# A change to a kernel

A Trainium2 kernel in raw Bass. Each change is traced through the code before it is run; then its result is given, and at the end why.

## The inputs

From the reference program:

~~~python
D_MODEL = 1024
BATCH = 1
SEQ = 256
DEPTH = 1
CHUNK = 64
EPS = 1e-6
ATTN_HEAD_DIM = 64
ATTN_WIDTH = D_MODEL // 2
ATTN_HEADS = ATTN_WIDTH // ATTN_HEAD_DIM
LEFT_CHUNKS = 8
BAND = (LEFT_CHUNKS + 1) * CHUNK
REL_CLIP = 128
N_REL = 2 * REL_CLIP + 1
DN_HEAD_DIM = 128
DN_WIDTH = D_MODEL - ATTN_WIDTH
DN_HEADS = DN_WIDTH // DN_HEAD_DIM
CONV_WIDTH = 4
MIX_WIDTH = ATTN_WIDTH + DN_WIDTH
IN_PROJ_WIDTH = 3 * ATTN_WIDTH + 4 * DN_WIDTH + 2 * DN_HEADS
PEER_HEADS = 8
PEER_KEY_DIM = 256
PEER_HALF = PEER_KEY_DIM // 2
N_KEYS = 128
N_EXPERTS = N_KEYS * N_KEYS
PEER_TOPK = 16
PEER_BLOCK = 128
HG_HEADS = 8
HG_DK = 128
HG_DV = 128
HG_KEY_WIDTH = HG_HEADS * HG_DK
HG_WIDTH = HG_HEADS * HG_DV
SB_HEADS = 16
SB_DH = 64
SB_WIDTH = SB_HEADS * SB_DH
SB_BLOCK = 128
FF_HIDDEN = (8 * D_MODEL + 3 * 256 - 1) // (3 * 256) * 256
IN_SPLITS = (HG_KEY_WIDTH, HG_KEY_WIDTH, HG_WIDTH, HG_WIDTH, SB_WIDTH, SB_WIDTH, SB_WIDTH, D_MODEL, D_MODEL)
IN_WIDTH = sum(IN_SPLITS)
def setup_inputs(seed=0):
    out = dict(first_inputs(seed))
    for name, value in second_inputs(seed + 1).items():
        if name != "x":
            out[name + "_2"] = value
    return out
def setup_inputs(seed=0):
    import zlib
    import numpy as np
    out = dict(_drawn_inputs(seed))
    spreads = {}
    factors = {'norm1_gain': 5.356,
     'attn_q_gain': 8.0,
     'attn_k_gain': 8.0,
     'attn_out_gain': 23.629,
     'dn_a_log': 3.118,
     'dn_out_gain': 7.685,
     'norm2_gain': 10.959,
     'peer_query_gain': 13.057,
     'norm1_gain_2': 3.928,
     'hg_out_norm_2': 107.8,
     'sb_q_norm_2': 40.235,
     'sb_k_norm_2': 36.854,
     'norm2_gain_2': 14.806}
    for name, (base, spread) in spreads.items():
        noise = np.random.default_rng([zlib.crc32(name.encode()), seed]).standard_normal(out[name].shape)
        drawn = base * np.exp(spread * noise) if base else spread * noise
        out[name] = jnp.asarray(drawn.astype(out[name].dtype))
    for name, factor in factors.items():
        out[name] = (out[name] * factor).astype(out[name].dtype)
    return out
~~~

## The kernel

This version passes the check below. Parts that the changes do not touch are left out, as marked.

~~~python
from contextlib import ExitStack
import concourse.bass as bass
from concourse import mybir
F32 = mybir.dt.float32
F32R = mybir.dt.float32r
U32 = mybir.dt.uint32
ALU = mybir.AluOpType
ACT = mybir.ActivationFunctionType
AX = mybir.AxisListType.X
P = 128
D = 1024
KT = D // P
S = 256
TT = S // P
EPS = 1e-6
NEG = -1e30
SLOTS = 4
SLOT = 2048
# ... lines 19 to 21 left out
O_CONST = 0
# ... lines 23 to 27 left out
O_RING = O_W_LO + BUFFERS * UNIT
O_R = O_RING + SLOTS * SLOT
O_PICKS = O_R + P * S
O_ONE = O_PICKS + 3 * S + 640
O_ST = O_ONE + 2048
# ... lines 33 to 37 left out
    def add(self, count, source, cols, turned=False):
# ... lines 39 to 53 left out
        start, _, source, cols, _, _, _ = seg
# ... lines 55 to 80 left out
    def __init__(self, eng, sem, done=0):
        self.eng, self.sem, self.done = eng, sem, done
# ... lines 83 to 86 left out
class Pieces:
# ... lines 88 to 91 left out
    def __getitem__(self, key):
        _, k, tokens = key
        return self.piece(k)[:, k if k < 2 else (k + 2) % 4, tokens]
def build(nc, A, out):
    with ExitStack() as ctx:
        lead = ctx.enter_context(nc.sbuf_tensor("lead", [P, O_R], F32))
        mem = ctx.enter_context(nc.sbuf_tensor("mem", [P, WORDS - O_R], F32))
        mem_base = nc.sbuf_base - 4 * WORDS
        ps = ctx.enter_context(nc.psum_tensor("ps", [P, 8, 512], F32))
# ... lines 101 to 107 stand in the diff
        def lasting_sem(name):
            return ctx.enter_context(nc.semaphore(name))
        def sem(name):
            stage_sems.append(nc.alloc_semaphore(name))
            return stage_sems[-1]
# ... lines 113 to 116 left out
        def at(off, *shape):
            n = 1
            for s in shape:
                n *= s
            v = lead[:, off:off + n] if off < O_R else mem[:, off - O_R:off - O_R + n]
            if len(shape) == 2:
                v = v.rearrange("p (a b) -> p a b", b=shape[1])
            elif len(shape) == 3:
                v = v.rearrange("p (a b c) -> p a b c", b=shape[1], c=shape[2])
            return v
        def wide(ap, n):
            return ap.unsqueeze(2).to_broadcast([ap.shape[0], ap.shape[1], n])
# ... lines 129 to 135 left out
        iota = at(O_CONST + 896, P)
        zeros = at(O_CONST + 1024, P)
        eps = at(O_CONST + 1152, 1)
        tiny = at(O_CONST + 1160, 160)
# ... lines 140 to 156 left out
        landed = [lasting_sem(f"landed{i}") for i in range(SLOTS)]
        hi_ready, lo_ready = lasting_sem("hi_ready"), lasting_sem("lo_ready")
        unit_used, mod_used = lasting_sem("unit_used"), lasting_sem("mod_tile_used")
# ... lines 160 to 200 left out
        def split_hi(act, n, g, u, rounds):
# ... lines 202 to 204 left out
            act.copy(w_hi[g % BUFFERS], st.words(n, u * UNIT, UNIT)).then_inc(hi_ready, 1)
        def split_lo(dve, n, g, u, rounds):
            dve.wait_ge(hi_ready, rounds * (UPC * SLOTS) + (g + 1))
            dve.tensor_tensor(w_lo[g % BUFFERS], st.words(n, u * UNIT, UNIT), w_hi[g % BUFFERS].bitcast(F32),
                              ALU.subtract).then_inc(lo_ready, 1)
# ... lines 210 to 216 left out
        def product_group(pe, c, g, rounds, kind, left, norm=None):
            for k in range(KT):
# ... lines 219 to 222 left out
                if kind == "t":
                    for tt in range(TT):
                        ts = slice(tt * P, (tt + 1) * P)
# ... lines 226 to 269 left out
        def transposes(pe, pairs):
            for o, i in pairs:
                last = pe.transpose(o, i, ident[0:i.shape[0], 0:i.shape[0]])
            return last
        def turn_rows(pe, rows, s_t, b0=0):
# ... lines 275 to 278 left out
        def turned_hi(act, s_t, s_hi, b0=0, o_hi=O_X_HI):
# ... lines 280 to 305 left out
        O_B = O_A + TT * D
# ... lines 307 to 357 left out
        def norm_roots(act, rows, src, s_sq, s_src=None):
# ... lines 359 to 366 left out
        class Norm:
# ... lines 368 to 372 left out
            def inverse(self, dve):
# ... lines 374 to 433 left out
        class Turn:
# ... lines 435 to 437 left out
            def inverse(self, dve):
# ... lines 439 to 443 left out
            def pair(self, v, q):
# ... lines 445 to 458 left out
        HA, DA = 8, 64
# ... lines 460 to 463 left out
        O_BT = O_B + 4096 + 6144
# ... lines 465 to 483 left out
        heads = lambda tt, first: p1[:, tt, first * DA:(first + HA) * DA].rearrange("p (h d) -> p h d", d=DA)
        with nc.Block() as block:
# ... lines 486 to 502 left out
            def _(pool):
# ... lines 504 to 507 left out
                for m, op, fill, base, pattern, mult in (
# ... lines 509 to 511 left out
                    step(pool.affine_select(out=m, in_=m, compare_op=op, fill=fill, base=base,
                                            pattern=[[pattern, P]], channel_multiplier=mult))
                pool.iota(iota, pattern=[[1, P]], base=0, channel_multiplier=0,
                          allow_small_or_imprecise_dtypes=True).then_inc(s_const, 1)
# ... lines 516 to 747 left out
        def level_masks(pool, masks, levels, sem_steps, flip):
            step = Steps(pool, sem_steps)
            step(pool.memset(masks, 0.0))
            for i in range(levels):
# ... lines 752 to 755 left out
                step(pool.affine_select(out=v, in_=v, compare_op=ALU.is_ge, fill=0.0, base=-lo,
                                        pattern=[[-2 * s_, P // (2 * s_)], [0, s_]], channel_multiplier=1))
                step(pool.affine_select(out=v, in_=v, compare_op=ALU.is_ge, fill=0.0, base=lo + s_ - 1,
                                        pattern=[[2 * s_, P // (2 * s_)], [0, s_]], channel_multiplier=-1))
# ... lines 760 to 783 left out
        s_tr, s_ev_v, s_ev_a, s_sc, s_diff, s_exp, s_pt, s_ptv, s_o, s_osq, s_ostd, s_dv = (
# ... lines 785 to 788 left out
        s_gpre, s_ge, s_gl, s_g, s_gcm, s_ln, s_root = (sem("dn_" + n) for n in (
            "gate_sum", "gate_exp", "gate_ln", "gate", "cumulated", "norm_ln", "norm_roots"))
        with nc.Block() as block:
# ... lines 792 to 805 left out
            def _(dve):
# ... lines 807 to 817 left out
                for half in range(2):
                    hs = slice(half * 4, half * 4 + 4)
# ... lines 820 to 842 left out
                dve.tensor_copy(g_wide, wide(g_, P)).then_inc(s_g, 1)
                dve.wait_ge(s_ge, 3)
# ... lines 845 to 848 left out
                dve.tensor_tensor(fit, strict_low.unsqueeze(1).to_broadcast([P, U, P]), wide(beta_, P), ALU.mult).then_inc(s_fit, 1)
# ... lines 850 to 863 left out
            def _(act):
# ... lines 865 to 871 left out
                act.activation(tmp_, tmp_, ACT.Exp, scale=-1.0).then_inc(s_ge, 1)
                act.wait_ge(s_par_dn, 32)
                act.activation(dn_par[:, 8:12], dn_par[:, 0:4], ACT.Exp).then_inc(s_ge, 1)
                act.activation(by_tile(beta_), ab[:, :, 0, :], ACT.Exp, scale=-1.0).then_inc(s_ge, 1)
# ... lines 876 to 888 left out
                act.wait_ge(s_ge, 1)
                act.activation(tmp_, tmp_, ACT.Ln, bias=1.0).then_inc(s_gl, 1)
                for i in range(2):
                    act.wait_ge(s_ssum, i + 1)
                    act.activation(qk_roots[:, i, :], psf[:, 2560:3584], ACT.Ln, bias=eps).then_inc(s_ln, 1)
                for i in range(2):
                    act.wait_ge(s_ln, i + 1)
                    act.activation(qk_roots[:, i, :], qk_roots[:, i, :], ACT.Exp, scale=-0.5).then_inc(s_root, 1)
# ... lines 897 to 900 left out
            def _(pe):
# ... lines 902 to 910 left out
                def products(half):
                    def product(n, second):
                        hd = 4 * half + n
                        rows = slice(hd % 2 * DA, hd % 2 * DA + DA)
# ... lines 915 to 944 left out
                for b in range(6):
# ... lines 946 to 951 left out
                    transposes(pe, [(ps[:, prob_bank[b], j * P:(j + 1) * P],
                                     prob[:, (4 * b + j) // 3, (4 * b + j) % 3 * P:(4 * b + j) % 3 * P + P])
                                    for j in range(4)]).then_inc(s_pt, 1)
# ... lines 955 to 969 left out
                for u in range(U):
                    mm = pe.matmul(psf[:, 2560 + u * P:2560 + (u + 1) * P], g_wide[:, u, :], upper, start=True, stop=True)
# ... lines 972 to 975 left out
        T, TI = (at(O_C + 2 * 1024 + i * 512, U, HP) for i in range(2))
# ... lines 977 to 982 left out
        kdec = at(O_X_LO + 512, HD, P)
        assert O_C + 8 * 1024 <= WORDS
# ... lines 985 to 990 stand in the diff
        with nc.Block() as block:
            @block.sync
# ... lines 993 to 997 left out
                load_fills(sp, PE_SUMS[0] + FILLS + 1, PE_SUMS[1] + FILLS)
            @block.gpsimd
# ... lines 1000 to 1005 stand in the diff
            @block.scalar
            def _(act):
                act.activation(eg_, gc_, ACT.Exp).then_inc(s_gexp, 1)
                act.activation(qgT, gcB[:, HD:U, :], ACT.Exp).then_inc(s_gexp, 1)
                act.wait_ge(s_diff, 2)
                act.activation(Dm, Dm, ACT.Exp).then_inc(s_dexp, 1)
                act.activation(DT, DT, ACT.Exp).then_inc(s_dexp, 1)
                act.activation(egk_[:, 0:HD], egk_[:, 0:HD], ACT.Exp).then_inc(s_gexp, 1)
                act.wait_ge(s_tk, 1)
                act.wait_ge(s_beg, 1)
                kt = psf[:, 2048:3072].rearrange("p (u t) -> p u t", t=P)
# ... lines 1017 to 1022 left out
            def _(dve):
# ... lines 1024 to 1045 left out
                dve.tensor_tensor(AT, psf[:, 1024:2048].rearrange("p (u t) -> p u t", t=P), DT, ALU.mult).then_inc(s_L, 1)
            @block.tensor
            def _(pe):
                for b in range(2):
# ... lines 1050 to 1054 left out
                    if b == 0:
                        transposes(pe, [(psf[:, 2048 + u * P:2048 + (u + 1) * P],
# ... lines 1057 to 1067 left out
        (s_u, s_ue, s_uT, s_w, s_wT, s_st, s_ste, s_wS, s_vn, s_o, s_oe, s_std, s_dv) = (sem("delta_" + n) for n in (
            "u", "u0_copied", "u1_copied", "w", "w_copied", "state", "state_copied", "w_state", "v_new", "out",
            "out_sums", "out_std", "steps"))
        with nc.Block() as block:
# ... lines 1072 to 1077 stand in the diff
                    if i == 4:
                        pool.wait_ge(s_T, 2)
                    elif i > 4:
                        pool.wait_ge(s_xp, 2 * (i - 4))
                    pool.tensor_tensor(Cm[i % 4], L, lev[:, i:i + 1, 0:HP].to_broadcast([P, U, HP]), ALU.mult)\
                        .then_inc(s_C, 1)
                pool.wait_ge(s_gain_dn, 16)
                for tt in range(TT):
                    z3 = zsil[:, tt, :].rearrange("p (h d) -> p h d", d=P)
                    one = pool.tensor_tensor(z3, z3, dn_gain.unsqueeze(1).to_broadcast([P, HD, P]), ALU.mult)
                one.then_inc(s_gz, 1)
            @block.tensor
            def _(pe):
                def blocks(bank, u, left, right):
                    for rows, _ in ends:
                        mm = pe.matmul(ps[rows, bank, u % 4 * HP:(u % 4 + 1) * HP], left[rows, :], right[rows, :],
# ... lines 1094 to 1137 left out
                mm.then_inc(s_st, 1)
# ... lines 1139 to 1160 left out
            def _(act):
                act.activation(conv[:, 8:12, :], conv[:, 8:12, :], ACT.Silu).then_inc(s_silu, 1)
                act.copy(gate_row, ps[:, 7, :]).then_inc(s_silu, 1)
                for i in range(1, 6):
                    for a in range(2):
# ... lines 1166 to 1168 left out
                        act.copy(XC[:, 4 * a:4 * a + 4, :], ps[:, a, 0:256].rearrange("p (u t) -> p u t", t=HP)).then_inc(s_xe, 1)
                    if i == 1:
                        for tt in range(TT):
                            act.activation(at(O_C + 8 * 1024 + 128, 512), mix[:, tt, 0:512], ACT.Square,
                                           accum_out=tiny[:, 128 + tt:129 + tt]).then_inc(s_osq, 1)
                            act.wait_ge(s_osq, tt + 1)
                        act.activation(tiny[:, 130:132], tiny[:, 128:130], ACT.Sqrt, bias=eps, scale=1.0 / 512).then_inc(s_ostd, 1)
# ... lines 1176 to 1182 left out
                act.copy(XL[0:HP, :, :], ps[0:HP, 0, :].rearrange("p (u t) -> p u t", t=HP)).then_inc(s_xe, 1)
                for rows, cols in ends:
                    act.copy(TI_all[rows, :, cols], TI[rows, :, :]).then_inc(s_diag, 1)
                act.wait_ge(s_w, 1)
                act.copy(wT, ps[:, 2, :].rearrange("p (u t) -> p u t", t=P)).then_inc(s_wT, 1)
                act.wait_ge(s_st, 1)
                act.copy(state, ps[:, 3, :].rearrange("p (u t) -> p u t", t=P)).then_inc(s_ste, 1)
# ... lines 1190 to 1203 left out
            def _(dve):
                step = Steps(dve, s_dv)
                for i in range(6):
                    for a in range(2):
# ... lines 1208 to 1214 left out
                        dve.tensor_tensor(v, v, half_columns(ps[:, 4 + a, 0:256], i, 1), ALU.subtract).then_inc(s_T, 1)
# ... lines 1216 to 1237 left out
                dve.tensor_tensor(vnew[:, HD:U, :], vnew[:, HD:U, :], ps[:, 4, :].rearrange("p (u t) -> p u t", t=P),
                                  ALU.subtract).then_inc(s_vn, 1)
# ... lines 1240 to 1309 left out
        def product_rows(tt, j=0):
# ... lines 1311 to 1337 left out
        NH, KD, NK, TOP = 8, 256, 128, 16
        acts = at(O_R, P, S)
        CLEAR = 83
        O_Q = O_R + CLEAR * S
        qT = at(O_Q - 2 * NH * S, 2 * NH, S)
        qrows = at(O_Q, TT, NH * KD)
        score = at(O_Q, TT * 2 * NH, NK)
        O_K = O_Q + TT * NH * KD
# ... lines 1346 to 1348 left out
        O_V = O_K + 768
        best = at(O_V, TT * 2 * NH, TOP)
        best_at = at(O_V + 512, TT * 2 * NH, TOP)
        best_ix = at(O_V + 1024, TT * 2 * NH, TOP)
        picked = at(O_V + 1536, TT * NH, TOP)
        picked_at = at(O_V + 1792, TT * NH, TOP)
        O_M = O_V + 2048
        cand = at(O_M, TT * NH, TOP * TOP)
# ... lines 1357 to 1363 stand in the diff
                "qT_dve", "qT_act", "scores", "scores_dve", "scores_act", "steps"))
        norm2 = Norm("norm2", h, x, norm_scale, norm_shift, at(O_P1, KT, S))
        with nc.Block() as block:
# ... lines 1367 to 1370 left out
            def _(sp):
                sp.dma_start(x_spill, at(O_R, TT * D)).then_inc(s_sp, 16)
                sp.dma_start(keys[:, 0, :], A["peer_sub_keys_1"][0]).then_inc(s_ld, 16)
                sp.dma_start(keys[:, 1, :], A["peer_sub_keys_2"][0]).then_inc(s_ld, 16)
                sp.dma_start(q_gain, A["peer_query_gain"].to_broadcast([P, KD])).then_inc(s_ld, 16)
# ... lines 1376 to 1378 left out
            def _(pe):
# ... lines 1380 to 1389 left out
                for b in range(8):
# ... lines 1391 to 1397 left out
                    transposes(pe, [(ps[:, b, (u % 2) * S + tt * P:(u % 2) * S + (tt + 1) * P],
                                     qrows[:, tt, u * P:(u + 1) * P])
                                    for u in (2 * b, 2 * b + 1) for tt in range(TT)]).then_inc(s_t, 1)
# ... lines 1401 to 1410 left out
            def _(dve):
# ... lines 1412 to 1433 left out
                for b in range(0, 8, 2):
                    dve.wait_ge(s_t, b + 1)
                    dve.tensor_copy(qT[:, 2 * b:2 * b + 2, :], ps[:, b, :].rearrange("p (a t) -> p a t", t=S)).then_inc(s_tv, 1)
                for b in range(0, 8, 2):
                    dve.wait_ge(s_sc, b + 1)
                    dve.tensor_copy(score[:, 4 * b:4 * b + 4, :], ps[:, b, :].rearrange("p (a t) -> p a t", t=P)).then_inc(s_scv, 1)
            @block.scalar
            def _(act):
                def roots(c):
                    act.wait_ge(s_qa, c + 1)
                    act.wait_ge(s_qv, c + 1)
                    for i in range(4):
                        tt, hd, n = i // 2, 2 * c + i % 2, 4 * c + i
                        act.activation(at(O_Q - 4096 + n * KD, KD), qrows[:, tt, hd * KD:(hd + 1) * KD], ACT.Square,
                                       accum_out=tiny[:, n:n + 1]).then_inc(s_sq, 1)
                    act.wait_ge(s_sq, 4 * c + 4)
                    act.activation(tiny[:, 32 + 4 * c:36 + 4 * c], tiny[:, 4 * c:4 * c + 4], ACT.Sqrt, bias=eps,
# ... lines 1451 to 1455 left out
                split_groups(act, split_hi, 4, n_query, 4, lambda c: act.copy(
                    qrows[:, 1, c * 512:(c + 1) * 512], ps[:, c % 2 * 4 + 1, :]).then_inc(s_qa, 1), beside, AHEAD)
                roots(3)
                for b in range(1, 8, 2):
                    act.wait_ge(s_t, b + 1)
                    act.copy(qT[:, 2 * b:2 * b + 2, :], ps[:, b, :].rearrange("p (a t) -> p a t", t=S)).then_inc(s_ta, 1)
                for b in range(1, 8, 2):
                    act.wait_ge(s_sc, b + 1)
# ... lines 1464 to 1481 stand in the diff
        (s_xsum, s_xsq, s_ld, s_rd0, s_rd1, s_pr, s_ah, s_al, s_rows, s_udv) = (sem("up_" + n) for n in (
            "x_rows", "x_squares", "x_loaded", "acts_loaded0", "acts_loaded1", "weights", "weights_hi", "weights_lo",
            "rows_done", "steps"))
        s_rd = (s_rd0, s_rd1)
        s_late, s_gate, s_gt, s_gtc, s_grow = (sem(n) for n in (
            "late_tiles_loaded", "gate_column", "gate_turned", "gate_turned_out", "gate2_row"))
        x_back = at(O_R + TT * D, TT, D)
        got = [at(o, 1024) for o in (O_ONE, O_ST)]
        UG = P // 4
        expert_sems = retired()
        a_hi, a_lo = ([atr(first, 1024)] + [atr(rest + q % 2 * 1024, 1024) for q in range(1, UG)]
                      for first, rest in ((O_ONE + 1024, O_X_HI), (O_PICKS, O_X_LO)))
        with nc.Block() as block:
# ... lines 1495 to 1500 stand in the diff
            def _(sp):
                st.issue(sp, n_up[0] + 24)
                sp.wait_ge(s_pr, 12)
# ... lines 1504 to 1507 left out
                sp.wait_ge(s_pr, 10)
                sp.dma_start(at(O_R + TT * D, TT * D), x_spill).then_inc(s_ld, 16)
                st.issue(sp, n_in2a[0] + SLOTS)
            @block.tensor
            def _(pe):
                def gates(b):
                    pe.wait_ge(s_o1, b + 1)
                    pe.wait_ge(s_o2, b + 1)
                    if b >= 4:
                        pe.wait_ge(s_ge, b - 3)
# ... lines 1518 to 1520 left out
                    mm.then_inc(s_gm, 1)
                for c in range(DG):
                    if c >= 2:
                        pe.wait_ge(s_G, c - 1)
                    for k in range(KT):
# ... lines 1526 to 1528 left out
                        for m in range(4):
                            ms = slice(m * P, (m + 1) * P)
                            for i, (a, b) in enumerate(((0, 0), (0, 1), (1, 0))):
                                mm = pe.matmul(ps[:, c % 2 * 2 + m // 2, m % 2 * S:(m % 2 + 1) * S], parts[a][:, ms],
                                               (x_hi, x_lo)[b][:, k, :], start=k == 0 and i == 0 and m % 2 == 0,
                                               stop=k == KT - 1 and i == 2, skip_group_check=True)
# ... lines 1535 to 1549 stand in the diff
                for i in range(2 * P - 4):
                    if i % 8 == 0:
                        pe.wait_ge(s_al, i // 8 + 1)
# ... lines 1553 to 1562 left out
                for i in range(2 * P - 4, 2 * P):
                    half(i, 1).then_inc(unit_used, 1)
            @block.scalar
# ... lines 1566 to 1581 stand in the diff
                        act.wait_ge(unit_used, used_value(g1 + 8 * q - 9))
# ... lines 1583 to 1589 stand in the diff
                    if u % 8 == 3 and u > 8:
# ... lines 1591 to 1604 stand in the diff
                gelu(DG - 1)
                store(DG - 1)
                for i in range(3, 2 * P):
                    split_hi(act, n1 + i // UPC, g1 + i, i % UPC, 0)
# ... lines 1609 to 1619 stand in the diff
            def _(dve):
                step = Steps(dve, s_dv)
                u32 = lambda ap: ap.bitcast(U32)
                def top16(values, top, where, rows):
                    for r in rows:
                        one = dve.max(top[:, r, 0:8], values[:, r, :])
                        yield
                    step(one)
                    for r in rows:
                        one = dve.max_index(u32(where[:, r, 0:8]), top[:, r, 0:8], values[:, r, :])
                        yield
                    step(one)
                    for r in rows:
                        one = dve.match_replace(values[:, r, :], top[:, r, 0:8], values[:, r, :], -3.0e38)
                        yield
                    step(one)
                    for r in rows:
                        one = dve.max(top[:, r, 8:16], values[:, r, :])
                        yield
                    step(one)
                    for r in rows:
# ... lines 1641 to 1683 stand in the diff
                        dve.wait_ge(s_gm, b - 1)
                    for j in range(GT):
                        one = dve.tensor_scalar(one1[b % 2][:, j, :], iota, pick(0, b * GT + j), None, ALU.is_equal)
                    one.then_inc(s_o1, 1)
                    for j in range(GT):
                        one = dve.tensor_scalar(one2[b % 2][:, j, :], iota, pick(1, b * GT + j), pick(2, b * GT + j),
# ... lines 1690 to 1720 stand in the diff
                weights_lo(0)
                step = Steps(dve, s_udv)
# ... lines 1723 to 1792 left out
        (s_d, s_e, s_z, s_m, s_p, s_dv, s_cross, s_o, s_oc, s_osq, s_ostd, s_oinv, s_gate) = (
            sem("hgrn_" + n) for n in (
                "exponents", "exps", "scaled", "level_product", "level_taken", "steps", "cross_copied", "out", "out_copied",
                "out_squares", "out_std", "out_inverse", "out_gate"))
# ... lines 1797 to 1802 left out
        with nc.Block() as block:
# ... lines 1804 to 1818 left out
            def _(pe):
# ... lines 1820 to 1897 left out
                def sums(j):
                    pe.wait_ge(s_sp, j + 1)
                    pe.wait_ge(s_zc, (2, 3, 4, 4)[j])
                    if j == 3:
                        pe.wait_ge(s_hc, 3)
                    for hd in range(GH):
                        v = spl[j % 2]
                        pe.matmul(ps[:, 4 + hd, 0:S], low, v[:, hd, 0:S], start=True, stop=False)
                        pe.matmul(ps[:, 4 + hd, P:S], ones, v[:, hd, S:384], start=False, stop=True)
                        mm = pe.matmul(ps[:, 4 + hd, S:384], low, v[:, hd, S:384], start=True, stop=True)
                    mm.then_inc(s_r, 1)
                def heads(j):
# ... lines 1910 to 1993 left out
            def _(dve):
# ... lines 1995 to 2071 left out
                def normed(i):
# ... lines 2073 to 2378 left out
        with nc.Block() as block:
# ... lines 2380 to 2435 left out
            def _(dve):
                def tiles(c):
# ... lines 2438 to 2476 left out
def kernel(**inputs):
# ... lines 2478 to 2482 left out
    for name in NAMES:
        a = np.ascontiguousarray(inputs[name])
        if name == "w_ada":
            tiles = a[0].T.reshape(48, P, D).copy()
# ... lines 2487 to 2504 left out
~~~

## The check

Each version is built for the chip and then run in the instruction-level simulator with its race detector on. The run must end, and the outputs must be finite and agree with the reference within bounds. A version can fail by a data race, a semaphore race, a deadlock, NaN or inf, wrong values, a read of memory that it has not written, or a refusal by the build. The simulator fills memory that was never written with NaN and refuses most reads of bytes that still belong to an earlier tile.

## Change 1, to the kernel above

~~~diff
--- before.py
+++ after.py
@@ -101,7 +101,8 @@
         psf = ps[:, :, :].rearrange("p b n -> p (b n)")
         ctx.enter_context(nc.allow_non_contiguous_dma(reason="short rows of small parameters"))
         x_spill = nc.dram_tensor("x_spill", (P, TT * D), F32, kind="Internal").ap()
-        act_spill = nc.dram_tensor("act_spill", (P, P * S), F32, kind="Internal").ap()
+        act_spill = nc.dram_tensor("act_spill", (P, P * P), F32, kind="Internal").ap()
+        gate_table = nc.dram_tensor("gate_table", (P, P * P), F32, kind="Internal").ap()
         gate_rows = nc.dram_tensor("gate_rows", (1, D), F32, kind="Internal").ap()
         rel_ext = nc.dram_tensor("rel_ext", (8, 384), F32, kind="Internal").ap()
         stage_sems = []
@@ -985,6 +986,8 @@
         Cm = [at(O_H + i * 512, U, HP) for i in range(4)]
         state = at(O_X_HI, HD, P)
         qgT = at(O_X_HI + 512, HD, P)
+        blank = at(O_BT, 1024)
+        s_blank, s_cleared = sem("gate_blank_zeroed"), lasting_sem("gate_table_cleared")
         (s_zero, s_gbias, s_gexp, s_diff, s_dexp, s_beg, s_tk, s_kk, s_L, s_dv) = (sem("dn_" + n) for n in (
             "inverse_cleared", "gate_bias_loaded", "gate_exps", "differences", "decays", "beta_decay",
             "k_transposed", "grams", "lower", "steps"))
@@ -1000,6 +1003,8 @@
             def _(pool):
                 pool.memset(TI_all[HP:P, :, 0:HP], 0.0).then_inc(s_zero, 1)
                 pool.wait_ge(s_zero, 1)
+                pool.memset(blank, 0.0).then_inc(s_blank, 1)
+                pool.wait_ge(s_blank, 1)
                 pool.wait_ge(s_dexp, 2)
                 pool.affine_select(out=DT, in_=DT, compare_op=ALU.is_ge, fill=0.0, base=0, pattern=[[0, U], [1, P]],
                                    channel_multiplier=-1).then_inc(s_upper, 1)
@@ -1072,6 +1077,10 @@
             @block.sync
             def _(sp):
                 load_fills(sp, PE_SUMS[1] + FILLS, 3 * KT)
+                sp.wait_ge(s_blank, 1)
+                for i in range(4):
+                    sp.dma_start(gate_table[:, i * 4096:(i + 1) * 4096].rearrange("p (a b) -> p a b", b=1024),
+                                 blank.unsqueeze(1).to_broadcast([P, 4, 1024])).then_inc(s_cleared, 16)
             @block.gpsimd
             def _(pool):
                 for i in range(6):
@@ -1357,7 +1366,6 @@
         part_of = at(O_M + 4096, 2, P)
         part_u = at(O_M + 4352, 2, P)
         assert O_M + 4608 <= O_R + P * S
-        pickT = at(O_PICKS, 3, S)
         (s_ld, s_qa, s_qv, s_sq, s_std, s_qn, s_kt, s_kto, s_t, s_tv, s_ta, s_sc, s_scv, s_sca, s_dv) = (
             sem("query_" + n) for n in (
                 "params", "rows_act", "rows_dve", "squares", "std", "normed", "keys_transposed", "keysT", "transposed",
@@ -1464,18 +1472,33 @@
                     act.copy(score[:, 4 * b:4 * b + 4, :], ps[:, b, :].rearrange("p (a t) -> p a t", t=P)).then_inc(s_sca, 1)
         query_sems = retired()
         GT = 4
-        NB4 = S // GT
+        NB4 = P // GT
         GATE0 = 20
-        slots = [8 * c + u for c in range(GATE0, 31) for u in (1, 2, 3, 5, 6, 7)][:NB4]
+        PAIRS = NH // 2
+        GU = 19
+        slots = [8 * c + u for c in range(GATE0, 31) for u in (1, 4, 6)][:NB4]
         slot_of = {u: b for b, u in enumerate(slots)}
         one1 = [at(O_ONE + i * GT * P, GT, P) for i in range(2)]
         one2 = [at(O_ONE + 1024 + i * GT * P, GT, P) for i in range(2)]
-        staged = at(O_ST, 1024)
+        pair_eq = at(O_ONE, 4 * TOP, TOP)
+        pair_u = at(O_ONE + 1024, 4, TOP)
+        pair_of = at(O_ONE + 1088, 4, TOP)
+        found = at(O_ONE + 1152, 4, TOP)
+        staged = [at(O_ST + i * 512, 512) for i in range(2)]
         G = at(O_R, P, S)
-        pick = lambda i, t, n=1: at(O_PICKS + i * S + t, n)
-        (s_G, s_st, s_route, s_dv, s_e, s_gn, s_t, s_pt, s_o1, s_o2, s_gm, s_ge) = (sem("experts_" + n) for n in (
-            "gelu", "acts_stored", "routed", "steps", "exp", "normed", "picks_transposed", "picksT", "onehot1",
-            "onehot2", "gate_product", "gate_out"))
+        pickT = at(O_PICKS, 3, P)
+        picks = [at(O_PICKS + 512 + i * P, P) for i in range(2)]
+        token = at(O_PICKS + 768, 1)
+        low_ix = at(O_PICKS + 832, 2, TOP)
+        full_ix = at(O_PICKS + 864, 2, TOP)
+        pick = lambda i, t, n=1: at(O_PICKS + i * P + t, n)
+        cells = bass.AP(gate_table.tensor, 0, [[1, P * P * P], [1, 1]])
+        def pair_cols(r):
+            return slice(2 * TOP * r, 2 * TOP * (r + 1))
+        (s_G, s_st, s_tok, s_route, s_dv, s_e, s_pair, s_gn, s_t, s_pt, s_o1, s_o2, s_gm, s_ge, s_put) = (
+            sem("experts_" + n) for n in (
+                "gelu", "acts_stored", "tokens", "routed", "steps", "exp", "pair_gates", "normed", "picks_transposed",
+                "picksT", "onehot1", "onehot2", "gate_product", "gate_out", "gates_scattered"))
         n0, g0 = n_down
         DG = P // 4
         n1, g1 = n_up
@@ -1495,6 +1518,19 @@
             @block.gpsimd
             def _(pool):
                 nc.clear_and_free_semaphores(query_sems)
+                pool.iota(token, pattern=[[0, 1]], base=0, channel_multiplier=1,
+                          allow_small_or_imprecise_dtypes=True).then_inc(s_tok, 1)
+                pool.wait_ge(s_tok, 1)
+                pool.wait_ge(s_cleared, 64)
+                for hd in range(NH):
+                    pool.wait_ge(s_pair, hd // 2 + 1)
+                    if hd:
+                        pool.wait_ge(s_put, 16 * TOP * hd)
+                    for j in range(TOP):
+                        c = hd * TOP + j
+                        pool.indirect_dma_start(
+                            out=cells, out_offset=bass.IndirectOffsetOnAxis(ap=picks[0][:, c:c + 1].bitcast(U32), axis=0),
+                            in_=picks[1][:, c:c + 1], in_offset=None, compute_op=ALU.add).then_inc(s_put, 16)
                 store_gate(pool)
                 load_gate(pool, gate2)
             @block.sync
@@ -1535,15 +1571,14 @@
                         mm.then_inc(unit_used, 1)
                         if u == KT * GATE0 - 2:
                             pe.wait_ge(s_gn, 1)
-                            transposes(pe, [(psf[:, 2048 + (i * TT + tt) * P:2048 + (i * TT + tt + 1) * P],
-                                             pickT[:, i, tt * P:(tt + 1) * P])
-                                            for i in range(3) for tt in range(TT)]).then_inc(s_t, 1)
+                            transposes(pe, [(psf[:, 2048 + i * P:2048 + (i + 1) * P], pickT[:, i, :])
+                                            for i in range(3)]).then_inc(s_t, 1)
                         if u in slot_of:
                             gates(slot_of[u])
                 def half(i, tt):
                     tile, c = divmod(i, 2)
                     q = tile // 4
-                    ts = slice(tile % 4 * S + tt * P, tile % 4 * S + (tt + 1) * P)
+                    ts = slice(tt * 512 + tile % 4 * P, tt * 512 + (tile % 4 + 1) * P)
                     return three(pe, ps[:, 4 + 2 * tt + c, :], [v[q][:, ts] for v in (a_hi, a_lo)],
                                  [w[(g1 + i) % BUFFERS] for w in (w_hi, w_lo)], tile == 0, tile == P - 1)
                 pe.wait_ge(s_ge, NB4)
@@ -1566,16 +1601,21 @@
             def _(act):
                 def gelu(c):
                     act.wait_ge(unit_used, used_value(g0 + KT * c + 7))
-                    if c:
-                        act.wait_ge(s_st, 16 * c)
-                    act.activation(staged, psf[:, c % 2 * 1024:(c % 2 + 1) * 1024], ACT.Gelu).then_inc(s_G, 1)
+                    if c >= 2:
+                        act.wait_ge(s_st, 16 * (c - 1))
+                    tiles = psf[:, c % 2 * 1024:(c % 2 + 1) * 1024].rearrange("p (m t) -> p m t", t=S)
+                    act.activation(G[:, 4 * c:4 * c + 4, 0:P], tiles[:, :, 0:P], ACT.Gelu)
+                    act.activation(staged[c % 2].rearrange("p (m t) -> p m t", t=P), tiles[:, :, P:S], ACT.Gelu)\
+                        .then_inc(s_G, 1)
                 def store(c):
                     act.wait_ge(s_G, c + 1)
-                    act.dma_start(act_spill[:, c * 1024:(c + 1) * 1024], staged).then_inc(s_st, 16)
-                def load_acts(q):
+                    act.dma_start(act_spill[:, c * 512:(c + 1) * 512], staged[c % 2]).then_inc(s_st, 16)
+                def load_parts(q):
                     if q >= 2:
                         act.wait_ge(s_al, q - 1)
-                    act.dma_start(got[q % 2], act_spill[:, q * 1024:(q + 1) * 1024]).then_inc(s_rd[q % 2], 16)
+                    for half, table in enumerate((gate_table, act_spill)):
+                        act.dma_start(got[q % 2][:, half * 512:(half + 1) * 512], table[:, q * 512:(q + 1) * 512])\
+                            .then_inc(s_rd[q % 2], 16)
                 def weights_hi(q):
                     act.wait_ge(s_pr, q + 1)
                     if q >= 2:
@@ -1583,7 +1623,7 @@
                     act.copy(a_hi[q], got[q % 2]).then_inc(s_ah, 1)
                 def gate_out(b):
                     act.wait_ge(s_gm, b + 1)
-                    act.copy(G[:, :, b * GT:(b + 1) * GT],
+                    act.copy(G[:, :, P + b * GT:P + (b + 1) * GT],
                              ps[:, 4 + b % 4, :].rearrange("p (t i) -> p i t", i=P)).then_inc(s_ge, 1)
                 for u in range(KT * DG):
                     split_hi(act, n0 + u // UPC, g0 + u, u % UPC, 0)
@@ -1591,14 +1631,19 @@
                         gelu(u // 8 - 1)
                     if u % 8 == 4 and u > 8:
                         store(u // 8 - 1)
+                    if u % GU == GU - 1 and u // GU < PAIRS:
+                        act.wait_ge(s_route, u // GU + 1)
+                        v = picks[1][:, pair_cols(u // GU)]
+                        act.activation(v, v, ACT.Exp).then_inc(s_e, 1)
                     if u == KT * GATE0 - 5:
-                        act.wait_ge(s_route, 1)
+                        act.wait_ge(s_route, PAIRS + 1)
                         act.activation(pickT[:, 2, :], pickT[:, 2, :], ACT.Exp).then_inc(s_e, 1)
                     if u - 5 in slot_of:
                         gate_out(slot_of[u - 5])
                     if u == KT * DG - 5:
                         act.wait_ge(s_gm, NB4)
-                        load_acts(0)
+                        act.wait_ge(s_put, 16 * TOP * NH)
+                        load_parts(0)
                 weights_hi(0)
                 for i in range(3):
                     split_hi(act, n1, g1 + i, i, 0)
@@ -1609,11 +1654,11 @@
                     q = i // 8
                     if i == 3:
                         act.wait_ge(s_st, 16 * DG)
-                        load_acts(1)
+                        load_parts(1)
                     if i % 8 == (3 if q else 6) and q + 1 < UG:
                         weights_hi(q + 1)
                     if i % 8 == 7 and q + 2 < UG:
-                        load_acts(q + 2)
+                        load_parts(q + 2)
                 load_roots(act)
                 norm_roots(act, h, x, s_xsq, s_xsum)
             @block.vector
@@ -1641,43 +1686,99 @@
                         one = dve.max_index(u32(where[:, r, 8:16]), top[:, r, 8:16], values[:, r, :])
                         yield
                     step(one)
+                def sums(heads, row0):
+                    for n in heads:
+                        a, b = best[:, row0 + 2 * (n - heads[0]), :], best[:, row0 + 2 * (n - heads[0]) + 1, :]
+                        one = dve.tensor_tensor(cand[:, n, :].rearrange("p (a b) -> p a b", b=TOP), wide(a, TOP),
+                                                b.unsqueeze(1).to_broadcast([P, TOP, TOP]), ALU.add)
+                        yield
+                    step(one)
+                def pair_routing(r):
+                    rows, heads = range(4 * r, 4 * r + 4), range(2 * r, 2 * r + 2)
+                    rs, hs = slice(4 * r, 4 * r + 4), slice(2 * r, 2 * r + 2)
+                    yield from top16(score, best, best_at, rows)
+                    step(dve.tensor_copy(best_ix[:, rs, :], u32(best_at[:, rs, :])))
+                    if r == 0:
+                        dve.wait_ge(s_cleared, 64)
+                    yield from sums(heads, 4 * r)
+                    yield from top16(cand, picked, picked_at, heads)
+                    at_ = u32(picked_at[:, hs, :])
+                    halves_u = u32(pair_u).rearrange("p (h f) j -> p h f j", f=2)
+                    dve.tensor_scalar(halves_u[:, :, 0, :], at_, 4, None, ALU.logical_shift_right)
+                    one = dve.tensor_scalar(halves_u[:, :, 1, :], at_, 15, None, ALU.bitwise_and)
+                    yield
+                    step(one)
+                    one = dve.tensor_copy(pair_of, u32(pair_u))
+                    yield
+                    step(one)
+                    one = dve.tensor_tensor(pair_eq, wide(pair_of.rearrange("p r j -> p (r j)"), TOP),
+                                            iota[:, 0:TOP].unsqueeze(1).to_broadcast([P, 4 * TOP, TOP]), ALU.is_equal)
+                    for _ in range(3):
+                        yield
+                    step(one)
+                    e4 = pair_eq.rearrange("p (r j) a -> p r j a", j=TOP)
+                    one = dve.tensor_tensor(e4, e4, best_ix[:, rs, :].unsqueeze(2).to_broadcast([P, 4, TOP, TOP]), ALU.mult)
+                    for _ in range(3):
+                        yield
+                    step(one)
+                    one = dve.tensor_reduce(found.rearrange("p r j -> p (r j)"), pair_eq, AX, ALU.add)
+                    for _ in range(3):
+                        yield
+                    step(one)
+                    pair = found.rearrange("p (h f) j -> p h f j", f=2)
+                    dve.wait_ge(s_tok, 1)
+                    one = dve.tensor_scalar(low_ix, pair[:, :, 1, :], float(P), token, ALU.mult, ALU.add)
+                    yield
+                    step(one)
+                    one = dve.scalar_tensor_tensor(out=full_ix, in0=pair[:, :, 0, :], scalar=float(P * P), in1=low_ix,
+                                                   op0=ALU.mult, op1=ALU.add)
+                    yield
+                    step(one)
+                    dve.tensor_copy(u32(picks[0][:, pair_cols(r)]), full_ix.rearrange("p h j -> p (h j)"))
+                    pk = picked[:, hs, :]
+                    dve.tensor_tensor(picks[1][:, pair_cols(r)].rearrange("p (h j) -> p h j", j=TOP), pk,
+                                      pk[:, :, 0:1].to_broadcast([P, 2, TOP]), ALU.subtract).then_inc(s_route, 1)
+                def pair_gates(r):
+                    dve.wait_ge(s_e, r + 1)
+                    v = picks[1][:, pair_cols(r)].rearrange("p (h j) -> p h j", j=TOP)
+                    total, inverse = tiny[:, 2 * r:2 * r + 2], tiny[:, 32 + 2 * r:34 + 2 * r]
+                    one = dve.tensor_reduce(total, v, AX, ALU.add)
+                    yield
+                    step(one)
+                    one = dve.reciprocal(inverse, total)
+                    yield
+                    step(one)
+                    dve.tensor_tensor(v, v, wide(inverse, TOP), ALU.mult).then_inc(s_pair, 1)
                 def routing():
-                    yield from top16(score, best, best_at, range(TT * 2 * NH))
-                    step(dve.tensor_copy(best_ix, u32(best_at)))
+                    rs = slice(2 * NH, 4 * NH)
+                    yield from top16(score, best, best_at, range(2 * NH, 4 * NH))
+                    step(dve.tensor_copy(best_ix[:, rs, :], u32(best_at[:, rs, :])))
                     yield
-                    for tt in range(TT):
+                    yield from sums(range(NH, 2 * NH), 2 * NH)
+                    yield from top16(cand, picked, picked_at, range(NH, 2 * NH))
+                    at_ = u32(at(O_V + 1792 + P, P))
+                    step(dve.tensor_scalar(u32(part_u[:, 0, :]), at_, 4, None, ALU.logical_shift_right))
+                    step(dve.tensor_scalar(u32(part_u[:, 1, :]), at_, 15, None, ALU.bitwise_and))
+                    step(dve.tensor_copy(part_of, u32(part_u)))
+                    yield
+                    eq = at(O_M, P, TOP)
+                    for half in range(2):
+                        step(dve.tensor_tensor(eq, wide(part_of[:, half, :], TOP),
+                                               iota[:, 0:TOP].unsqueeze(1).to_broadcast([P, P, TOP]), ALU.is_equal))
+                        for _ in range(5):
+                            yield
                         for hd in range(NH):
-                            a = best[:, tt * 16 + 2 * hd, :]
-                            b = best[:, tt * 16 + 2 * hd + 1, :]
-                            one = dve.tensor_tensor(cand[:, tt * NH + hd, :].rearrange("p (a b) -> p a b", b=TOP), wide(a, TOP),
-                                                    b.unsqueeze(1).to_broadcast([P, TOP, TOP]), ALU.add)
+                            e3 = eq[:, hd * TOP:(hd + 1) * TOP, :]
+                            ix = best_ix[:, 2 * NH + 2 * hd + half, :]
+                            one = dve.tensor_tensor(e3, e3, ix.unsqueeze(1).to_broadcast([P, TOP, TOP]), ALU.mult)
                             yield
-                    step(one)
-                    yield from top16(cand, picked, picked_at, range(TT * NH))
-                    for tt in range(TT):
-                        at_ = u32(at(O_V + 1792 + tt * P, P))
-                        step(dve.tensor_scalar(u32(part_u[:, 0, :]), at_, 4, None, ALU.logical_shift_right))
-                        step(dve.tensor_scalar(u32(part_u[:, 1, :]), at_, 15, None, ALU.bitwise_and))
-                        step(dve.tensor_copy(part_of, u32(part_u)))
-                        yield
-                        eq = at(O_M, P, TOP)
-                        for half in range(2):
-                            step(dve.tensor_tensor(eq, wide(part_of[:, half, :], TOP),
-                                                   iota[:, 0:TOP].unsqueeze(1).to_broadcast([P, P, TOP]), ALU.is_equal))
-                            for _ in range(5):
-                                yield
-                            for hd in range(NH):
-                                e3 = eq[:, hd * TOP:(hd + 1) * TOP, :]
-                                ix = best_ix[:, tt * 16 + 2 * hd + half, :]
-                                one = dve.tensor_tensor(e3, e3, ix.unsqueeze(1).to_broadcast([P, TOP, TOP]), ALU.mult)
-                                yield
-                            step(one)
-                            step(dve.tensor_reduce(pickT[:, half, tt * P:(tt + 1) * P], eq, AX, ALU.add))
-                            for _ in range(5):
-                                yield
-                        pk = picked[:, tt * NH:(tt + 1) * NH, :]
-                        step(dve.tensor_tensor(pickT[:, 2, tt * P:(tt + 1) * P].rearrange("p (h j) -> p h j", j=TOP), pk,
-                                               pk[:, :, 0:1].to_broadcast([P, NH, TOP]), ALU.subtract))
+                        step(one)
+                        step(dve.tensor_reduce(pickT[:, half, :], eq, AX, ALU.add))
+                        for _ in range(5):
+                            yield
+                    pk = picked[:, NH:2 * NH, :]
+                    step(dve.tensor_tensor(pickT[:, 2, :].rearrange("p (h j) -> p h j", j=TOP), pk,
+                                           pk[:, :, 0:1].to_broadcast([P, NH, TOP]), ALU.subtract))
                     dve.drain().then_inc(s_route, 1)
                 def gated_onehots(b):
                     if b >= 2:
@@ -1690,31 +1791,50 @@
                                                 ALU.is_equal, ALU.mult)
                     one.then_inc(s_o2, 1)
                 def weights(q):
-                    dve.wait_ge(s_rd[q % 2], 16 * (q // 2 + 1))
-                    dve.tensor_tensor(got[q % 2], got[q % 2], at(O_R + q * 1024, 1024), ALU.mult).then_inc(s_pr, 1)
+                    dve.wait_ge(s_rd[q % 2], 32 * (q // 2 + 1))
+                    dve.wait_ge(s_G, q + 1)
+                    v = got[q % 2].rearrange("p (h i t) -> p h i t", i=4, t=P)
+                    dve.tensor_tensor(v, v, G[:, 4 * q:4 * q + 4, :].rearrange("p i (h t) -> p h i t", t=P), ALU.mult)\
+                        .then_inc(s_pr, 1)
                 def weights_lo(q):
                     dve.wait_ge(s_ah, q + 1)
                     dve.tensor_tensor(a_lo[q], got[q % 2], a_hi[q].bitcast(F32), ALU.subtract).then_inc(s_al, 1)
-                route = routing()
                 for u in range(KT * DG):
                     if u == KT * DG - 1:
                         dve.wait_ge(s_ge, NB4)
                         weights(0)
                     split_lo(dve, n0 + u // UPC, g0 + u, u % UPC, 0)
-                    for _ in range(3 if u % 4 == 3 else 2):
-                        next(route, None)
+                    r, v = divmod(u, GU)
+                    if r < PAIRS:
+                        if v == 0:
+                            route = pair_routing(r)
+                        for _ in range(3 if v % 2 else 2):
+                            next(route, None)
+                        if v == GU - 2:
+                            for _ in route:
+                                pass
+                    else:
+                        if u == GU * PAIRS:
+                            route = routing()
+                        for _ in range(3 if u % 4 == 3 else 2):
+                            next(route, None)
+                    if 1 <= r <= PAIRS:
+                        if v == 1:
+                            gate = pair_gates(r - 1)
+                        if 1 <= v <= 3:
+                            next(gate, None)
                     if u == KT * GATE0 - 6:
                         for _ in route:
                             pass
                     if u == KT * GATE0 - 3:
-                        dve.wait_ge(s_e, 1)
+                        dve.wait_ge(s_e, PAIRS + 1)
                         g3 = pickT[:, 2, :].rearrange("p (a j) -> p a j", j=TOP)
-                        step(dve.tensor_reduce(tiny[:, 0:16], g3, AX, ALU.add))
-                        step(dve.reciprocal(tiny[:, 16:32], tiny[:, 0:16]))
-                        dve.tensor_tensor(g3, g3, wide(tiny[:, 16:32], TOP), ALU.mult).then_inc(s_gn, 1)
+                        step(dve.tensor_reduce(tiny[:, 64:72], g3, AX, ALU.add))
+                        step(dve.reciprocal(tiny[:, 72:80], tiny[:, 64:72]))
+                        dve.tensor_tensor(g3, g3, wide(tiny[:, 72:80], TOP), ALU.mult).then_inc(s_gn, 1)
                     if u == KT * GATE0 + 1:
                         dve.wait_ge(s_t, 1)
-                        dve.tensor_copy(at(O_PICKS, 3 * S), psf[:, 2048:2048 + 3 * S]).then_inc(s_pt, 1)
+                        dve.tensor_copy(at(O_PICKS, 3 * P), psf[:, 2048:2048 + 3 * P]).then_inc(s_pt, 1)
                         dve.wait_ge(s_pt, 1)
                     if u - 2 in slot_of:
                         gated_onehots(slot_of[u - 2])
~~~

### Trace

1. Hunks in order.
   - DRAM: `act_spill` halves to (P, P*P), and `gate_table` is added at (P, P*P).
   - Blank: `blank` is 1024 words at `O_BT`, with `s_blank` and a lasting `s_cleared`. Pool zeroes it and SP sends four DMAs into the table.
   - The old `pickT` declaration goes. NB4 becomes 32, with new slots and pair scratch in `O_ONE`. `staged` becomes two 512-word halves, and `picks`, `token`, `low_ix` and `full_ix` join `O_PICKS`.
   - Pool: iota, then 128 accumulating scatters on `s_put`.
   - PE: three transposes instead of six, and new `ts` in `half`.
   - ACT: gelu is split between G and `staged[c % 2]`, with a later `s_st` wait. `load_parts` and the pair Exps are new.
   - DVE: pair routing, pair gates, one-tile `routing`, and `weights` over both halves.

2. Table clearing. Is every cell written before an add? Each DMA covers 4096 columns from a 1024-word blank repeated 4 times; 4*4096 = 16384 = P*P. Four increments give 64, and Pool runs `wait_ge(s_cleared, 64)` first. A source may repeat in a DMA, per the Trainium skill's DMA page. DVE also waits for 64 before `sums` first writes `cand`, so reuse of blank's bytes there is covered. What else uses `O_BT` in between is in left-out lines.

3. Scatter index. `low_ix` = i2*128 + token, and `full_ix` adds i1*16384. The maximum is 2^21 - 1, exact in fp32 and inside `cells` (2^21 elements). Within one DMA each partition has another token, so indices are unique. The 16 picks of a head are different (a, b) pairs, so its 16 DMAs touch different cells. Two heads may pick one expert; the wait `16 * TOP * hd` is the full total of all earlier scatters (256 for hd=1, 1792 for hd=7). This closes the lost-add hazard that the DMA page names.

4. Table layout. Row i1, columns i2*128+token; `load_parts(q)` takes columns 512q to 512q+511, which is four i2 tiles of 128 tokens. `weights` pairs h=0 (table) with G columns 0:128 (gelu) and h=1 (`act_spill`) with G columns 128:256 (gates). `half` reads `tt*512 + tile%4*128`, the same order. Whether the expert tile's partition is i1 rests on left-out lines.

5. Scratch. `pair_eq` takes O_ONE 0..1023; `pair_u`, `pair_of` and `found` end at 1216. One-hots start at u=163; the pairs end by u=74. In `O_PICKS`: pickT 0..383, picks 512..767, token 768, low 832..863, full 864..895, of 1408 words. `a_lo[0]` covers these words later, after ACT's `wait_ge(s_put, 2048)` and the chain load, weights, `s_ah`. Closed.

6. G written early. `gelu(c)` runs at u = 8c+11 and writes rows 4c..4c+3. Routing data starts at row 83, which first meets c=20, at u=171. ACT has passed `wait_ge(s_route, PAIRS + 1)` at u=155, and DVE exhausts the route at u=154. Gate columns of all rows first go out at u=166. Closed. The completion wait of the earlier x spill from O_R is in left-out lines.

7. Pair schedule. For r=0, v=17 (u=17) drains the generator and ACT's Exp comes at u=18; DVE's gate steps come at u=20, 21, 22. For r=3 the Exp is at u=75 and the steps at 77..79. `s_e` reaches 4, then 5 from u=155. No cycle.

8. Shared `step` counter: can the interleaved generators mislabel a wait? At v=2 `reciprocal` is emitted and left pending. At v=3 the row-3 `max_index` is stepped first, so its wait is met by `reciprocal`, which is earlier in program order. After that wait, `match_replace` runs rows 0 and 1 only, and their `max_index` precedes `reciprocal`. The gate's own step then waits for the row-3 increment before row 3 is replaced at v=4. Increments come in DVE order, since the queue is strict FIFO. For r=4 the first 16-row loop has no step in u=77..79. Harmless.

9. Operands. `e4` times the index broadcast has three free dims. `weights` also has three. The bitcast picks are 4-byte with a [P,1] index. Slots: 11*3 = 33 cut to 32; the last is u=244, its one-hot u=246, its output u=249, all before u=251. The transposes fill psf 2048..2431, copied at u=161 before the one-hots.

10. Loads. `load_parts` issues two DMAs on `s_rd[q % 2]`, and the wait is 32*(q//2+1), the full total. The next load on that parity waits `s_al >= q-1`, after that total was consumed. Closed, one semaphore per buffer.

11. Stores. Formerly `if c: act.wait_ge(s_st, 16 * c)` meant every issued store was complete. Now:
   `if c >= 2: act.wait_ge(s_st, 16 * (c - 1))`
   `act.dma_start(act_spill[...], staged[c % 2]).then_inc(s_st, 16)`
   - u=11 gelu(0), u=12 store(0): 16 pending.
   - u=19 gelu(1), no store wait; u=20 store(1): both may be in flight, up to 32 pending.
   - u=27 gelu(2) waits `s_st >= 16`, meaning store(0), then writes `staged[0]`.

   Does anything finish store(0) before store(1) issues? `store(1)` waits only `s_G >= 2`, an ACT compute count; `unit_used` is a PE count. Neither follows the DMA. So the 16 can come from store(1), or from a mixture.

12. Could one queue order them? The DMA page says completion is not FIFO per issuing engine, and that two DMAs in flight on one semaphore can satisfy a wait meant for the first; it asks for one semaphore per in-flight slot. Middle trip c=16: the wait is 240, stores 0..15 are issued, and `gelu(15)` established only 224. Either store 14 or 15 can supply the last 16. Last trip c=31: wait 480, with stores 29 and 30 open. The pattern repeats on each trip from c=2. The same block splits its loads over `s_rd0` and `s_rd1`, while `s_st` stays single.

13. Consequence: `gelu(2)` may overwrite `staged[0]` while store(0) reads it. The ambiguous wait is met as a semaphore fault first; the overwrite is its data side. The final `wait_ge(s_st, 16 * DG)` is a full total and sound.

14. Weighing. Scatter, routing order and layout hold as printed. The unseen lines (O_BT use, x spill wait) give no finding. The fault that the code shows on every schedule is the shared `s_st` with two stores in flight, first at c=2, long before the weights stage. The forecast is a semaphore race there. A smaller doubt is whether the 16 unordered scatters of a head would be judged by their whole target instead of by cell.

Verdict before the run: it fails with a semaphore race (chance of passing: 17 in 100).

### Result

The version failed with a semaphore race.

~~~text
SemaphoreRace: Activation (I-9460) waits for semaphore $117 experts_acts_stored >= 16, which can be met by Activation (I-9417) (incremented it to 16) and also by Activation (I-9442) (incremented it to 32): on hardware the wait may pass after either.
~~~

## Trying a fix

Step 11 found it: the message's wait for 16 on experts_acts_stored is that of gelu(2), I-9417 is store(0) and I-9442 is store(1). An order between stores is missing; waiting inside store(c) supplies it and leaves every total of s_st unchanged.

~~~diff
--- before.py
+++ after.py
@@ -1610,4 +1610,6 @@
                 def store(c):
                     act.wait_ge(s_G, c + 1)
+                    if c:
+                        act.wait_ge(s_st, 16 * c)
                     act.dma_start(act_spill[:, c * 512:(c + 1) * 512], staged[c % 2]).then_inc(s_st, 16)
                 def load_parts(q):
~~~

Each store is now issued after the full total 16 * c of the earlier ones, so its increments are ordered behind every count that gelu waits for, and the final 16 * DG still holds. No new semaphore or space is needed, and each wait follows stores already issued, so no cycle arises. The main risk was hidden until now: the 16 unordered accumulating scatters of a head may be judged by the whole table, and left-out lines may use blank's bytes. Chance of passing: 57 in 100.

The patched version passed the check.

The pass confirms that the order between stores was the missing part; the patched version was not run on a chip. The patch cures the fault and keeps the two `staged` halves, so `gelu(c)` can still run while `store(c - 1)` is open. It gives up two open stores, which one semaphore per half would keep. The wait in `gelu` now repeats what `store(c - 1)` already established.

## Why change 1 failed

The deciding rule is in the DMA page of the Trainium skill: completion is not FIFO per issuing engine, and two DMAs in flight on one semaphore can fill each other's count. Before the change, `if c:` with `act.wait_ge(s_st, 16 * c)` asked for the full total of all issued stores. Without an order between stores, a chip could let `gelu(2)` overwrite `staged[0]` while `store(0)` still reads it, and spill wrong activations (not run).

The trace in hindsight. Steps 11 and 12 decided it and hold, as do their counts for c = 2, c = 16 and c = 31. The patched version keeps the shared `step` counter of step 8 and the 16 unordered scatters per head doubted in step 14, so the check accepts both; that settles nothing about the chip. Use of `O_BT` (step 2), the expert tile's partition order (step 4) and the x spill wait (step 6) rested on left-out lines.

To carry over. When a single staging buffer becomes two and the wait is relaxed by one transfer, check whether two DMAs can now be in flight on one semaphore: a count identifies which has finished only if it is the full total of all issued DMAs, if each buffer has its own semaphore, or if, as in the patch, each DMA beyond the count is issued only after the counted ones' full total has arrived.
